# A change to a kernel

A Trainium2 kernel in raw Bass. Each change is traced through the code before it is run; then its result is given, and at the end why.

## The inputs

From the reference program:

~~~python
D_MODEL = 2048
BATCH = 1
SEQ = 256
DEPTH = 1
PLE_DIM = 256
MIX_WIDTH = D_MODEL
LRU_WIDTH = MIX_WIDTH // 2
LRU_BLOCKS = 16
LRU_BLOCK_DIM = LRU_WIDTH // LRU_BLOCKS
CONV_WIDTH = 4
LRU_C = 8.0
HEAD_DIM = 64
N_HEADS = (MIX_WIDTH - LRU_WIDTH) // HEAD_DIM
N_KV = 4
HEADS_PER_KV = N_HEADS // N_KV
KV_W = N_KV * HEAD_DIM
CMP_LEN = 32
CMP_STRIDE = 16
CMP_HIDDEN = 256
SEL_BLOCK = 64
N_SELECT = 16
N_LOCAL_FORCED = 2
WINDOW = 512
Q_BLOCK = 128
SEL_Q_CHUNK = 32
N_BUCKETS = 32
MAX_DISTANCE = 128
D_FF = 4 * D_MODEL
NORM_EPS = 1e-6
NEG_INF = -1e30
FORCE_SCORE = 1e4
IN_SIZES = (LRU_WIDTH, LRU_WIDTH, N_HEADS * HEAD_DIM, KV_W, KV_W, KV_W, KV_W, KV_W, KV_W, 3 * N_HEADS)
IN_DIM = sum(IN_SIZES)
SPLIT_POINTS = tuple(int(v) for v in np.cumsum(IN_SIZES)[:-1])
DEPTH_2 = 2
CTX_LEN = 256
GRID_W = 64
D_MIX = D_MODEL
ATT_WIDTH = D_MIX // 2
POOL_WIDTH = D_MIX // 4
CONV_WIDTH_2 = D_MIX - ATT_WIDTH - POOL_WIDTH
ATT_HEADS = 8
ATT_HD = ATT_WIDTH // (2 * ATT_HEADS)
def setup_inputs(seed=0):
    out = dict(first_inputs(seed))
    for name, value in second_inputs(seed + 1).items():
        if name != "x":
            out[name + "_2"] = value
    return out
def setup_inputs(seed=0):
    import zlib
    import numpy as np
    out = dict(_drawn_inputs(seed))
    spreads = {}
    factors = {'lru_ba': 8.0,
     'lru_bx': 8.0,
     'cmp_pe_k': 5.624,
     'b_mod_2': 5.995,
     'norm_g_2': 6.825,
     'lambda_q1_2': 8.0,
     'lambda_k1_2': 7.837,
     'lambda_q2_2': 64.0,
     'lambda_k2_2': 64.0,
     'subln_g_2': 22.844,
     'pool_scale_2': 8.0,
     'b_dw_2': 55.855,
     'conv_ln_g_2': 39.476,
     'conv_ln_b_2': 64.0}
    for name, (base, spread) in spreads.items():
        noise = np.random.default_rng([zlib.crc32(name.encode()), seed]).standard_normal(out[name].shape)
        drawn = base * np.exp(spread * noise) if base else spread * noise
        out[name] = jnp.asarray(drawn.astype(out[name].dtype))
    for name, factor in factors.items():
        out[name] = (out[name] * factor).astype(out[name].dtype)
    return out
~~~

## The kernel

This version passes the check below. Parts that the changes do not touch are left out, as marked.

~~~python
from contextlib import ExitStack
import numpy as np
import concourse.bass as bass
from concourse import mybir
F32 = mybir.dt.float32
F32R = mybir.dt.float32r
ALU = mybir.AluOpType
ACT = mybir.ActivationFunctionType
AX = mybir.AxisListType
P = 128
SEQ = 256
TB = SEQ // P
D = 2048
KT = D // P
# ... lines 15 to 28 left out
TAPS = 31
MODCH = 3 * D // CH
VEC_TILES = 5
C_MIXPRE, C_MLPPRE, C_GLRU, C_GNSA, C_NG2, C_CONVW, C_CONVB, C_LAM = 0, 16, 32, 40, 48, 80, 112, 120
C_BA, C_BX, C_PSCALE, C_BDW, C_LNG, C_LNB, C_C, C_CCTX = 128, 136, 144, 152, 160, 168, 176, 192
C_BMOD, C_PEK, C_PEV = 256, 352, 368
# ... lines 35 to 65 left out
def build(nc, I, out):
    ctx = ExitStack()
    with ctx:
# ... lines 69 to 85 left out
        cols = sb("cols", [P, VEC_TILES * P])
# ... lines 87 to 95 left out
        ax_hi = sb("ax_hi", [P, KT, SEQ], F32R)
        ax_lo = sb("ax_lo", [P, KT, SEQ], F32R)
        with ExitStack() as st:
# ... lines 99 to 102 left out
            yb = sb("yb", [P, 2 * TB, D], F32, st)
            tmp = sb("tmp", [P, 4, 2, SEQ], F32, st)
            zst = sb("zst", [P, 2, 2 * TB, CH], F32, st)
# ... lines 106 to 118 left out
        with ExitStack() as st:
            zu = sb("zu", [P, TB, LRU], F32, st)
            zg = sb("zg", [P, TB, LRU], F32, st)
            uT = sb("uT", [P, 8, SEQ + 3], F32, st)
            gT = sb("gT", [P, 8, SEQ], F32, st)
            xc = sb("xc", [P, 8, SEQ], F32, st)
            rT = sb("rT", [P, 8, SEQ], F32, st)
            igT = sb("igT", [P, 8, SEQ], F32, st)
            aT = sb("aT", [P, 8, SEQ], F32, st)
            thT = sb("thT", [P, 8, SEQ], F32, st)
            wabd = sb("wabd", [P, 8, P], F32, st)
            wxbd = sb("wxbd", [P, 8, P], F32, st)
            spt = sb("spt", [P, 8, 8], F32, st)
            rsb = sb("rsb", [P, SEQ], F32, st)
        with ExitStack() as st:
# ... lines 134 to 148 left out
            G = sb("G", [P, 16, HANKEL], F32, st)
# ... lines 150 to 156 left out
        with ExitStack() as st:
# ... lines 158 to 162 left out
            rope = sb("rope", [P, 2, TB, 64], F32, st)
# ... lines 164 to 166 left out
            subg = sb("subg", [P, P], F32, st)
# ... lines 168 to 187 left out
        ps = ctx.enter_context(nc.psum_tensor("ps", [P, 8, CH], F32))
# ... lines 189 to 230 left out
        def after(name, what):
            i = [ph.name for ph in PH].index(name) + 1
            return (PH[i].count if i < len(PH) else {"s0": s, "c0": c, "z0": zc})[what]
        xa, xb = yb[:, 0:TB], yb[:, TB:2 * TB]
        PREPS = [
            dict(name="mix1", src=h, kt=KT, rms=True, mat=eye, xn=xb, hi=ax_hi, lo=ax_lo, off=0, tmp=tmp,
                 scale=lambda k: cols[:, C_MIXPRE + k:C_MIXPRE + k + 1], shift=None, units=0),
            dict(name="nsa", src=o1, kt=8, rms=True, mat=flip,
                 xn=kdup[:, :, :, :, :].rearrange("p b g d n -> p b (g d n)"), hi=ax_hi, lo=ax_lo, off=8,
                 tmp=sc[:, 0:2].rearrange("p a b c -> p (a b) c").rearrange("p (s two) c -> p s two c", two=2),
                 scale=lambda k: cols[:, C_GNSA + k:C_GNSA + k + 1], shift=None, units=after("in1g", "s0")),
            dict(name="mlp", src=h, kt=KT, rms=True, mat=eye, xn=xb, hi=ax_hi, lo=ax_lo, off=0, tmp=tmp,
                 scale=lambda k: cols[:, C_MLPPRE + k:C_MLPPRE + k + 1], shift=None, units=after("out1", "s0")),
            dict(name="ple", src=h, kt=KT, rms=False, mat=eye, xn=h, hi=ax_hi, lo=ax_lo, off=0, tmp=tmp,
                 scale=lambda k: ones[:, 0:1], shift=None, units=after("mlp", "s0")),
        ]
        for l in range(2):
            for sm in range(2):
                PREPS.append(dict(
                    name=f"m2_{l}{sm}", src=(h if sm == 0 else (xa if l == 0 else xb)), kt=KT, rms=True, mat=eye,
                    xn=((xb if l == 0 else xa) if sm == 0 else (xa if l == 0 else xb)), junk=zst[:, sm].rearrange("p a b -> p (a b)"), hi=(ax_hi, ay_hi)[sm], lo=(ax_lo, ay_lo)[sm], off=0, tmp=tmp,
                    scale=lambda k, l=l, sm=sm: modc[:, l, sm, 1, k:k + 1],
# ... lines 253 to 264 left out
        acc_out = sem("acc_out")
# ... lines 266 to 271 left out
        stage = sem("stage")
# ... lines 273 to 275 left out
        class Chain:
            def __init__(self, eng, name):
                self.eng, self.sem, self.n = eng, sem(name), 0
            def __call__(self, ins):
                self.n += 1
# ... lines 281 to 289 stand in the diff
            for i in range(peel):
                body(i, i % 2)
            pairs = (n - peel) // 2
            if pairs > 1:
                with eng.Fori(0, pairs) as p:
# ... lines 295 to 308 left out
        def z_stored(eng, chunks):
            for zp in range(2):
                eng.wait_ge(z_out[zp], 16 * ((chunks + 1 - zp) // 2))
# ... lines 312 to 320 left out
        def ev(name):
            if name not in one_shot:
                one_shot[name] = sem(name)
            return one_shot[name]
# ... lines 325 to 340 left out
        def _(sp):
# ... lines 342 to 391 left out
            for b in range(TB):
                sp.wait_ge(ev("fin_ready"), b + 1)
                sp.dma_start(out[0, b * P:b * P + P, :], yb[:, b]).then_inc(ev("out_done"), 16)
            sp.wait_ge(ev("out_done"), 16 * TB)
        @block.tensor
        def _(pe):
            mm = nc.tensor.matmul
            def prep(name, groups=None):
# ... lines 400 to 402 left out
                else:
                    pe.wait_ge(ev("post_done"), 4)
                for g in groups or range(pr["kt"] // 2):
# ... lines 406 to 408 left out
                    for k in range(2):
                        for b in range(TB):
                            src = pr["xn"][:, b, (2 * g + k) * P:(2 * g + k) * P + P]
                            dst = ps[:, 4 + g % 4, (k * TB + b) * P:(k * TB + b + 1) * P]
# ... lines 413 to 417 left out
            def unit(ph, sbase, i, odd, u, A, banks, width=CH, ready=None):
                pe.wait_ge(lo_ready, i * UPC + (sbase + u + 1))
                for k in range(UK):
                    kk = UK * u + k
                    for b, bank in enumerate(banks):
                        hi_, lo_ = A[b // TB]
                        tt = slice((b % TB) * P, (b % TB) * P + P)
                        dst = ps[:, bank, 0:width]
# ... lines 426 to 432 left out
            def gemm(name, A, fresh=None, turn=None):
                ph = BY[name]
                def body(i, odd):
                    if is0(i):
                        pe.wait_ge(acc_out, ph.c0)
                    else:
                        pe.wait_ge(acc_out, i + (ph.c0 - 1))
# ... lines 440 to 448 left out
            def mod_products(l, m_, units):
# ... lines 450 to 453 left out
                for u in units:
                    pe.wait_ge(raw_in[u], 16 * (ph.r0 // 4 + m_ + 1))
                    for k in range(UK):
                        ins = mm(ps[32 * k:32 * k + 32, 7, :], cvec[:, UK * u + k, :], raw[:, u, k],
                                 start=(u == 0), stop=(u == UPC - 1))
                    ins.then_inc(plain_used, 1)
            def mod_total(l, m_, modp):
                pe.wait_ge(ev("mod_part"), MODCH * l + m_ + 1)
                mm(ps[0:2, 7, :], sel[:, :], modp[:, :], start=True, stop=True).then_inc(ev("mod_sum"), 1)
            AX_, AY_ = (ax_hi, ax_lo), (ay_hi, ay_lo)
# ... lines 464 to 468 left out
            mm(ps[0:16, 6, :], relb[:, :], onehot[:, :], start=True, stop=True).then_inc(ev("bias_psum"), 1)
# ... lines 470 to 474 left out
            for src, b0, loaded in ((zu, 0, "lru_in"), (zg, 4, "lru_in2")):
                pe.wait_ge(ev(loaded), 16)
                for j in range(8):
                    for b in range(TB):
# ... lines 479 to 494 stand in the diff
            pe.wait_ge(ev("nsa_in"), 32)
            for j in range(8):
                for b in range(TB):
                    ins = mm(ps[:, j // 2, ((j % 2) * TB + b) * P:((j % 2) * TB + b + 1) * P],
                             zq[:, b, j * P:j * P + P], flip[:, :], start=True, stop=True)
            ins.then_inc(ev("nsa_qT"), 1)
            for b in range(TB):
                ins = mm(ps[:, 4, b * GATES:b * GATES + GATES], flip[:, :], zgt[:, b, :], start=True, stop=True)
# ... lines 503 to 539 left out
            for n in range(len(BATCH) + 3):
                if n < len(BATCH):
# ... lines 542 to 545 left out
                    for r_ in range(4):
# ... lines 547 to 553 left out
                        dst = ps[:, 2 * (n % 2) + r_ % 2, (r_ // 2) * nk:(r_ // 2 + 1) * nk]
# ... lines 555 to 605 left out
            def quarter(q, first):
                for j in range(8):
# ... lines 608 to 611 left out
                    for u in range(UPC):
# ... lines 613 to 621 left out
                        for k in range(UK):
                            kk = UK * u + k
                            for b in range(TB):
                                hi_, lo_ = AX_ if j < 4 else AY_
                                tt = slice(b * P, b * P + P)
                                dst = ps[:, ((ph.c0 + j) % 2) * 2 + b, :]
# ... lines 628 to 654 left out
            for l in range(2):
# ... lines 656 to 692 left out
                DB = DBATCH[l]
# ... lines 694 to 740 left out
                T = nq * P
# ... lines 742 to 776 left out
        def _(act):
# ... lines 778 to 799 left out
            def split(ph, sbase, i, u, width=CH, mult=1, rmult=1, rbase=None):
# ... lines 801 to 803 left out
                A(whi[:, u % 2, :, 0:width], raw[:, u, :, 0:width], ACT.Copy).then_inc(hi_ready, 1)
# ... lines 805 to 808 left out
            def gemm(name, gate=False, pre=False, turn=None):
# ... lines 810 to 818 left out
                def sigmoid(i, odd):
# ... lines 820 to 824 left out
                    A(zst[:, (ph.c0 + odd) % 2, 0:TB], acc(ph, odd), ACT.Sigmoid).then_inc(acc_out, 1)
# ... lines 826 to 828 left out
            def post(n, src, count):
                act.wait_ge(acc_out, count)
# ... lines 831 to 834 left out
            def mod_part(l, m_, modp):
                act.wait_ge(plain_used, BY[f"mod{l}"].p0 + UPC * (m_ + 1))
                A(modp[:, :], ps[:, 7, :], ACT.Copy).then_inc(ev("mod_part"), 1)
            def mod_row(l, m_, modst):
# ... lines 839 to 842 left out
                A(modst[:, m_ % 2, :], ps[0:2, 7, :], ACT.Copy).then_inc(ev("mod_row"), 1)
# ... lines 844 to 870 left out
            for dst, src in small:
                act.dma_start(dst, src).then_inc(const_in, 16)
# ... lines 873 to 878 left out
            for j, c0_ in enumerate((C_C, C_CCTX)):
                ins = A(cvec[:, :, j], cols[:, c0_:c0_ + KT], ACT.Silu)
            ins.then_inc(ev("cvec_ready"), 1)
            act.wait_ge(ev("lam_dot"), 1)
            A(lams[:, :, :], lams[:, :, :], ACT.Exp).then_inc(ev("lam_exp"), 1)
# ... lines 884 to 889 left out
            z_stored(act, 2 * LRU // CH)
            act.dma_start(zu[:, :, :], z1v[:, :, 0:LRU]).then_inc(ev("lru_in"), 16)
            act.dma_start(zg[:, :, :], z1v[:, :, LRU:2 * LRU]).then_inc(ev("lru_in2"), 16)
            z_stored(act, after("in1g", "z0"))
# ... lines 894 to 897 left out
            A(gT[:, :, :].rearrange("p a b -> p (a b)"), ps[:, 4:8, :].rearrange("p a b -> p (a b)"),
              ACT.Gelu_apprx_tanh).then_inc(ev("gT_ready"), 1)
            lam = cols[:, C_LAM:C_LAM + 8]
# ... lines 901 to 925 stand in the diff
            act.wait_ge(ev("nsa_kv"), 16)
            k4 = lambda b, i: zkv[:, b, i].rearrange("p (g d) -> p g d", d=64)
            for b in range(TB):
                for i, src in enumerate((0, 1, 2, 4)):
                    A(kdup[:, b, 4 * i:4 * i + 4, 0, :], k4(b, src), ACT.Copy).then_inc(ev("nsa_dup"), 1)
            act.wait_ge(ev("nsa_gr"), 1)
            A(gsig[:, :, :], ps[:, 4, 0:TB * GATES].rearrange("p (b n) -> p b n", b=TB), ACT.Sigmoid).then_inc(ev("nsa_gs"), 1)
            act.wait_ge(plain_used, BY["cmp"].p0 + 4)
            A(hg[:, :, :, :].rearrange("p a b c -> p (a b) c"), ps[:, 0:4, 0:60], ACT.Gelu_apprx_tanh).then_inc(ev("cmp_g"), 1)
            for n in range(len(BATCH) + 3):
                if n and n % 2 == 0 and n <= 2 * MODCH:
                    mod_row(0, n // 2 - 1, modst_a)
                if n < len(BATCH):
# ... lines 939 to 943 left out
                    for r_ in range(4):
                        ins = A(sc[:, n % 3, r_, 0:nk], sc[:, n % 3, r_, 0:nk], ACT.Exp, bias=sst[:, n % 4, 0, r_:r_ + 1],
                                accum_out=sst[:, n % 4, 1, r_:r_ + 1])
                    ins.then_inc(ev("S_exp"), 1)
                if 2 <= n < len(BATCH) + 2:
# ... lines 949 to 954 left out
                    if att == 0:
                        A(PT[0:NCMP, 0:4, :].rearrange("p a b -> p (a b)"), ps[0:NCMP, 4, :], ACT.Copy).then_inc(ev("S_PT"), 1)
                    else:
                        A(PT[:, 0:nq_, :].rearrange("p (x y) b -> p x (y b)", y=4), ps[:, 4:4 + nq_ // 4, :],
                          ACT.Copy).then_inc(ev("S_PT"), 1)
# ... lines 960 to 972 left out
            def hT_part(q, j):
                act.wait_ge(hT_psum, q * 4 + (j + 1))
                A(ay_hi[:, UK * j:UK * j + UK, :].rearrange("p (a b) c -> p a (b c)", b=2), ps[:, 4 + 2 * (j % 2):6 + 2 * (j % 2), :],
                  ACT.Copy).then_inc(hT_hi, 1)
            def quarter(q, first):
                for j in range(8):
                    for u in range(UPC):
# ... lines 980 to 983 left out
                        A(whi[:, u % 2], raw[:, u], ACT.Copy).then_inc(hi_ready, 1)
# ... lines 985 to 990 left out
            post(1, yb, after("mlp", "c0"))
# ... lines 992 to 994 left out
            for l in range(2):
                nq = 4 if l == 0 else 2
                T = nq * P
                presplit("in2_0" if l == 0 else "in2_1q")
# ... lines 999 to 1004 left out
                    prep("m2_01")
                for nm in (["in2_0"] if l == 0 else ["in2_1q", "in2_1kv", "in2_1r"]):
                    gemm(nm, pre=(nm in ("in2_0", "in2_1q")), turn="m2_11" if nm == "in2_1q" else None)
                boundary(act, 1)
                z2v = z2[l].rearrange("(b p) n -> p b n", p=P)
                z_stored(act, after(nm, "z0") - 1)
                for i, nm in enumerate(("k_cos", "k_sin")):
                    act.dma_start(rope[:, i, :, :], I[nm].rearrange("(b p) n -> p b n", p=P)).then_inc(ev("d_q"), 16)
                act.dma_start(q2[:, 0:nq, :], z2v[:, 0:nq, 0:1024]).then_inc(ev("d_q"), 16)
                act.dma_start(q2T[:, :, :].rearrange("p a b -> p (a b)").rearrange("p (b n) -> p b n", b=4)[:, 0:nq, :],
                              z2v[:, 0:nq, 5120:6144]).then_inc(ev("c_in0"), 16)
                act.dma_start(k2[:, :, :], z2v[:, :, 1024:2048]).then_inc(ev("d_k"), 16)
                act.dma_start(v2[:, :, :], z2v[:, :, 2048:3072]).then_inc(ev("d_in"), 16)
                g1 = I["subln_g_2"][l]
                act.dma_start(subg[:, :], bass.AP(g1.tensor, g1.offset, [[0, P], [1, P]])).then_inc(ev("d_in"), 16)
                for n in range(8):
                    act.wait_ge(ev("c_T0"), 8 * l + n + 1)
                    A(k2T[:, n, 0:T], ps[:, n, 0:T], ACT.Copy if n < 4 else ACT.Sigmoid).then_inc(ev("c_copy0"), 1)
                for n in range(0, 16, 2):
# ... lines 1024 to 1026 left out
                    A((q2T, k2T)[n // 8][:, n % 8, 0:nb * P], ps[:, n % 4, 0:nb * P], ACT.Copy).then_inc(ev("d_Tc"), 1)
                DB = DBATCH[l]
                base = len(DBATCH[0]) * l
                for n in range(len(DB) + 4):
                    if l == 0 and n and n % 2 == 0 and n <= 2 * MODCH:
                        mod_row(1, n // 2 - 1, modst_b)
                    if n < len(DB):
# ... lines 1034 to 1038 left out
                        for c_ in range(2):
                            ins = A(e2[:, n % 3, c_, 0:nk], ps[:, 2 * (n % 2) + c_, 0:nk], ACT.Exp, scale=0.125,
                                    bias=st2[:, n % 4, c_:c_ + 1], accum_out=st2[:, n % 4, 2 + c_:3 + c_])
                        ins.then_inc(ev("d_exp"), 1)
                    if 2 <= n < len(DB) + 2:
# ... lines 1044 to 1049 left out
                        A(a2T[:, b_ % 2, 0:nk], ps[:, 4 + b_ % 2, 0:nk], ACT.Copy).then_inc(ev("d_aTc"), 1)
                    if n >= 4:
                        b, hd = DB[n - 4]
                        act.wait_ge(ev("d_o"), base + n - 3)
                        link(A(unread, q2[:, b, hd * P:hd * P + P], ACT.Square,
# ... lines 1055 to 1057 left out
                        A(k2[:, 0:nq, :], k2[:, 0:nq, :], ACT.Silu).then_inc(ev("d_silu"), 1)
                    if l == 0 and n < 2 * MODCH and n % 2:
                        mod_part(1, n // 2, modp_b)
                A(ss2[:, 0:nq * H2], ss2[:, 0:nq * H2], ACT.Sqrt, bias=epsc[:, 0:1], scale=1.0 / P).then_inc(ev("d_sqrt"), 1)
                act.wait_ge(ev("d_pv"), base + len(DB))
                act.dma_start(zp_[:, 0:nq, 0:CH], z2v[:, 0:nq, 4096:4608]).then_inc(ev("c_zu"), 16)
                act.dma_start(zp_[:, 0:nq, CH:2 * CH], z2v[:, 0:nq, 4608:5120]).then_inc(ev("c_zg"), 16)
                z_stored(act, after("in2_0" if l == 0 else "in2_1r", "z0"))
                act.dma_start(zc_[:, 0:nq, :], z2v[:, 0:nq, 6144:6656]).then_inc(ev("c_zc"), 16)
                act.dma_start(rcn[:, :, :].rearrange("p g t -> p (g t)"), bass.AP(
                    I["k_rcount"].tensor, I["k_rcount"].offset, [[0, P], [1, 4 * SEQ]])).then_inc(ev("c_in"), 16)
                act.dma_start(wpl[:, :, :], I["w_pool_2"][l].rearrange("g c d -> c g d")).then_inc(ev("c_in"), 16)
                for hd in range(H2):
                    act.wait_ge(ev("d_yT"), 8 * l + hd + 1)
                    if l == 0:
                        A(q2T[:, hd, SEQ:2 * SEQ], ps[:, hd, SEQ:2 * SEQ], ACT.Copy).then_inc(ev("d_yTc"), 1)
                    A(ax_hi[:, hd, :], ps[:, hd, 0:SEQ], ACT.Copy).then_inc(ev("y_hi"), 1)
                boundary(act, 1)
                for n in range(12):
# ... lines 1077 to 1079 left out
                    if n < 4:
                        if n == 0:
                            act.wait_ge(ev("pads"), l + 1)
                        A(up[:, g, 0:nq // 2, 8:8 + SEQ], src.rearrange("p (s t) -> p s t", t=SEQ), ACT.Copy)\
# ... lines 1084 to 1088 left out
                A(av[:, :, 0:T], bv[:, :, 0:T], ACT.Square).then_inc(ev("c_sq"), 1)
                act.wait_ge(ev("c_s2"), l + 1)
                A(lnr[:, 1, 0:T], ps[:, 5, 0:T], ACT.Sqrt, bias=epsc[:, 0:1], scale=1.0 / 512).then_inc(ev("c_sd"), 1)
# ... lines 1092 to 1098 left out
                A(ax_hi[:, 8:12, :], gp[:, :, 0:SEQ], ACT.Copy).then_inc(ev("y_hi"), 1)
                for g in range(4):
                    act.wait_ge(ev("c_y"), 4 * l + g + 1)
                    A(ax_hi[:, 12 + g, :], gc[:, g, 0:SEQ], ACT.Copy).then_inc(ev("y_hi"), 1)
                boundary(act, 1)
                if l == 0:
                    for i in range(2):
                        act.dma_start(yb[:, 2 + i].rearrange("p (k t) -> p k t", t=SEQ), yT_d[:, 8 * i:8 * i + 8, :])                            .then_inc(ev(f"yT_in{i}"), 16)
                presplit(f"out2_{l}")
                if l == 0:
                    for u in range(UPC):
                        act.wait_ge(ev(f"yT_in{u // 2}"), 16)
                        A(ay_hi[:, UK * u:UK * u + UK, :].rearrange("p k t -> p (k t)"),
                          yb[:, 2 + u // 2, (u % 2) * 1024:(u % 2) * 1024 + 1024], ACT.Copy).then_inc(ev("yT_hi"), 1)
# ... lines 1113 to 1119 left out
        def _(dve):
# ... lines 1121 to 1145 left out
            def low(ph, i, u):
                dve.wait_ge(hi_ready, i * UPC + (ph.s0 + u + 1))
                V.tensor_tensor(wlo[:, u % 2, :, 0:ph.width], raw[:, u, :, 0:ph.width],
                                f32v(whi[:, u % 2, :, 0:ph.width]), ALU.subtract).then_inc(lo_ready, 1)
# ... lines 1150 to 1164 left out
            def evac_z(ph, i, odd):
                dve.wait_ge(unit_used, i * UPC + (ph.s0 + UPC))
                zp = (ph.z0 + odd) % 2
                if not (isinstance(i, int) and ph.z0 + i < 2):
                    dve.wait_ge(z_out[zp], i * 8 + 8 * (ph.z0 - zp))
                V.tensor_copy(zst[:, zp, 0:ph.ntb, 0:ph.width], acc(ph, odd)).then_inc(acc_out, 1)
            def evac_y(ph, i, odd):
                dve.wait_ge(unit_used, i * UPC + (ph.s0 + UPC))
                V.tensor_copy(yb[:, 0:ph.ntb, ocols(i)], acc(ph, odd)).then_inc(acc_out, 1)
            def evac_res(ph, i, odd):
# ... lines 1175 to 1179 left out
                ins.then_inc(acc_out, 1)
                dve.wait_ge(acc_out, i + (ph.c0 + 1))
# ... lines 1182 to 1184 left out
            def evac_gate(ph, i, odd):
                dve.wait_ge(acc_out, i + (ph.c0 + 1))
                sg = zst[:, (ph.c0 + odd) % 2, 0:TB]
                link(V.tensor_tensor(sg, sg, xb[:, :, ocols(i)], ALU.mult))
                V.tensor_tensor(h[:, :, ocols(i)], h[:, :, ocols(i)], sg, ALU.add).then_inc(gate_mul, 1)
            def post(n):
                gb = zst[:, 0].rearrange("p a b -> p (a b)")
                dve.wait_ge(ev("gb_in"), 16 * (n + 1))
                for b in range(TB):
# ... lines 1194 to 1197 left out
                    V.tensor_tensor(h[:, b], h[:, b], yb[:, b], ALU.add).then_inc(ev("post_done"), 1)
# ... lines 1199 to 1203 left out
            dve.nop().then_inc(acc_out, 1)
            dve.wait_ge(ev("vec_T"), 1)
            V.tensor_copy(cols[:, 0:512], ps[:, 4, :]).then_inc(ev("vec_cols"), 1)
            V.tensor_copy(cols[:, 512:640], ps[:, 5, 0:P]).then_inc(ev("vec_cols"), 1)
# ... lines 1208 to 1211 left out
            V.tensor_reduce(lams[:, :, :], lamt[:, :, :, :], AX.X, ALU.add).then_inc(ev("lam_dot"), 1)
            dve.wait_ge(ev("lam_exp"), 1)
            link(V.tensor_tensor(lamc[:, :], lams[:, :, 0], lams[:, :, 1], ALU.subtract))
            for l in range(2):
                V.tensor_scalar(lamc[:, l:l + 1], lamc[:, l:l + 1], LAM_INIT[l], None, ALU.add).then_inc(ev("lam_ready"), 1)
# ... lines 1217 to 1223 left out
            V.memset(wabd[:, :, :], 0.0).then_inc(ev("bd_zero"), 1)
            V.memset(wxbd[:, :, :], 0.0).then_inc(ev("bd_zero"), 1)
            V.memset(uT[:, :, 0:3], 0.0).then_inc(ev("uT_pad"), 1)
            dve.wait_ge(ev("lru_T"), 1)
# ... lines 1228 to 1245 stand in the diff
            link(V.tensor_scalar(spt[:, 4, :], spt[:, 3, :], 0.0, None, ALU.is_equal))
            link(V.tensor_tensor(spt[:, 3, :], spt[:, 3, :], spt[:, 4, :], ALU.add))
            link(V.reciprocal(spt[:, 3, :], spt[:, 3, :]))
            link(V.tensor_tensor(spt[:, 2, :], spt[:, 2, :], spt[:, 3, :], ALU.mult))
            link(V.tensor_tensor(spt[:, 2, :], spt[:, 2, :], spt[:, 4, :], ALU.add))
            link(V.tensor_tensor(spt[:, 2, :], spt[:, 2, :], spt[:, 1, :], ALU.mult))
            link(V.tensor_scalar(spt[:, 7, :], cols[:, C_LAM:C_LAM + 8], -1.0, 0.0, ALU.mult, ALU.max))
# ... lines 1253 to 1280 stand in the diff
                for i, src in enumerate((0, 1, 2, 4)):
                    V.tensor_copy(kdup[:, b, 4 * i:4 * i + 4, 1, :], zkv[:, b, src].rearrange("p (g d) -> p g d", d=64))\
                        .then_inc(ev("nsa_dup2"), 1)
            dve.wait_ge(ev("nsa_qT"), 1)
            V.tensor_copy(qT[:, :, :].rearrange("p (a b) t -> p a (b t)", b=2), ps[:, 0:4, :]).then_inc(ev("nsa_qc"), 1)
            for half in range(2):
# ... lines 1287 to 1289 left out
                if half == 0:
                    dve.wait_ge(ev("nsa_kc"), 1)
                    for kv in range(2):
                        for e in range(2):
                            rows = slice(64 * e, 64 * e + 64)
                            kt_ = kT[rows, 4 * kv:4 * kv + 4, e:SEQ]
                            src = bass.AP(kt_.tensor, kt_.offset, [list(kt_.ap[0]), [2, 16], [SEQ, 4], [16, NCMP]])
                            cb = (C_PEK, C_PEV)[kv]
                            pe_ = cols[rows, cb:cb + 16].unsqueeze(2).unsqueeze(3).broadcast_to([64, 16, 4, NCMP])
                            V.tensor_tensor(blk[rows, kv].rearrange("p m (g n) -> p m g n", g=4), src, pe_, ALU.add)\
# ... lines 1300 to 1303 left out
            for n in range(len(BATCH) + 3):
                if n < len(BATCH):
# ... lines 1306 to 1313 left out
                    for e in range(2):
                        bias = G[:, 4 * g + e:4 * g + 4:2, u0:u0 + step * (nk - 1) + 1:step]
# ... lines 1316 to 1323 left out
                if n >= 3:
# ... lines 1325 to 1337 left out
                    for r_ in range(4):
# ... lines 1339 to 1343 left out
                        else:
                            ins = V.scalar_tensor_tensor(out=oc, in0=pv, scalar=w, in1=oc, op0=ALU.mult, op1=ALU.add)
# ... lines 1346 to 1350 left out
            boundary(dve, 2)
            presplit("mlp")
            post(0)
# ... lines 1354 to 1361 stand in the diff
                                ps[:, 4 + 2 * (j % 2):6 + 2 * (j % 2), :],
                                f32v(ay_hi[:, UK * j:UK * j + UK, :]).rearrange("p (a b) c -> p a (b c)", b=2),
                                ALU.subtract).then_inc(hT_lo, 1)
            def evac_mlp(q, j, first=False):
                dve.wait_ge(unit_used, q * 32 + (ph.s0 + 4 * j + 4))
                src = ps[:, ((ph.c0 + j) % 2) * 2:((ph.c0 + j) % 2) * 2 + TB, :]
                if j < 4:
                    if j >= 2:
                        dve.wait_ge(hT_psum, q * 4 + (j - 1))
                    V.tensor_scalar(zst[:, (ph.c0 + j) % 2, 0:TB], src, 0.0, None, ALU.max).then_inc(acc_out, 1)
# ... lines 1372 to 1378 stand in the diff
                        if not (first and j == 0 and u < 2):
                            dve.wait_ge(hi_ready, q * 32 + (ph.s0 + 4 * j + u + 1))
# ... lines 1381 to 1390 stand in the diff
            boundary(dve, 2)
            post(1)
            dve.wait_ge(ev("pT_psum"), 1)
# ... lines 1394 to 1396 left out
            for n in range(4):
                dve.wait_ge(plain_used, ph.p0 + n + 1)
                V.tensor_copy(xb[:, :, n * CH:n * CH + CH], ps[:, ((ph.c0 + n) % 2) * 2:((ph.c0 + n) % 2) * 2 + TB, :])\
                    .then_inc(acc_out, 1)
            gemm("gate", evac_gate)
            boundary(dve, 2)
            for l in range(2):
                nq = 4 if l == 0 else 2
                ns = nq // 2
                T = nq * P
                presplit("in2_0" if l == 0 else "in2_1q")
                dve.wait_ge(ev("mod_T"), l + 1)
                mt = ps[:, 0, 0:64].rearrange("p (s w k) -> p s w k", s=2, w=2)
                for sm in range(2):
                    b0 = C_BMOD + 48 * l
                    V.tensor_tensor(modc[:, l, sm, 0, :], mt[:, sm, 0, :], cols[:, b0:b0 + KT], ALU.add)
                    link(V.scalar_tensor_tensor(out=modc[:, l, sm, 1, :], in0=mt[:, sm, 1, :], scalar=1.0,
                                                in1=cols[:, b0 + KT:b0 + 2 * KT], op0=ALU.add, op1=ALU.add))
# ... lines 1415 to 1428 left out
                for src in (q2, k2):
                    if src is q2:
                        dve.wait_ge(ev("d_q"), 48 * (l + 1))
# ... lines 1432 to 1436 left out
                    for b in range(TB):
# ... lines 1438 to 1450 left out
                        V.tensor_tensor(src[:, b, :], src[:, b, :], rtmp, ALU.add).then_inc(ev("d_rope"), 3)
                        nr_ += 3
                def conv_tap(tap):
                    if tap:
                        dve.wait_ge(ev("c_tap"), TAPS * l + tap)
                    for g in range(4):
                        w = cols[:, C_DW + P * l + 4 * tap + g:C_DW + P * l + 4 * tap + g + 1]
                        src = uc[:, g, 0:ns, tap:tap + SEQ]
                        dst = bv[:, g, 0:T].rearrange("p (s t) -> p s t", t=SEQ)
# ... lines 1460 to 1471 left out
                DB = DBATCH[l]
                base = len(DBATCH[0]) * l
                tap, per = 0, -(-TAPS // len(DB))
# ... lines 1475 to 1546 left out
                for g in range(4):
                    V.tensor_tensor(bv[:, g, 0:T], bv[:, g, 0:T], lnr[:, 0, 0:T], ALU.subtract).then_inc(ev("c_mu"), 1)
# ... lines 1549 to 1563 left out
                if l == 0:
                    for u in range(UPC):
                        dve.wait_ge(ev("yT_hi"), u + 1)
                        V.tensor_tensor(ay_lo[:, UK * u:UK * u + UK, :].rearrange("p k t -> p (k t)"),
                                        yb[:, 2 + u // 2, (u % 2) * 1024:(u % 2) * 1024 + 1024],
                                        f32v(ay_hi[:, UK * u:UK * u + UK, :]).rearrange("p k t -> p (k t)"),
                                        ALU.subtract).then_inc(ev("yT_lo"), 1)
# ... lines 1571 to 1587 left out
        def _(pool):
# ... lines 1589 to 1591 left out
            def prep(name):
                pr = PR[name]
                for g in range(pr["kt"] // 2):
                    k = pr["off"] + 2 * g
                    pool.wait_ge(a_hi, pr["t0"] + g + 1)
                    nc.gpsimd.tensor_tensor(pr["lo"][:, k:k + 2, :], pr["tmp"][:, g % 4], f32v(pr["hi"][:, k:k + 2, :]),
                                            ALU.subtract).then_inc(a_lo, 1)
            def store_z(name):
                ph = BY[name]
                z = zdst[name].rearrange("(b p) n -> p b n", p=P)
                def body(i, odd):
                    pool.wait_ge(acc_out, i + (ph.c0 + 1))
# ... lines 1604 to 1617 left out
            for dst, src in ((h[:, :, :], I["x"][0].rearrange("(b p) n -> p b n", p=P)),
                             (eye[:, :], I["k_eye"]), (flip[:, :], I["k_flip"]), (onehot[:, :], I["k_onehot"]),
                             (sel[:, :], I["k_sel"]), (anyc[:, :], I["k_anyc"])):
                dma(dst, src).then_inc(ev("h_in"), 16)
            for i, nm in enumerate(("lambda_q1_2", "lambda_k1_2", "lambda_q2_2", "lambda_k2_2")):
                a = I[nm]
                dma(lamr[:, :, i, :], bass.AP(a.tensor, a.offset, [[0, P], [64, 2], [1, 64]])).then_inc(ev("h_in"), 16)
            pool.wait_ge(ev("bias_row"), 1)
            dma(bias_d, crow[:, :]).then_inc(ev("bias_out"), 16)
            pool.wait_ge(ev("bias_out"), 16)
            boundary(pool, 3)
# ... lines 1629 to 1635 stand in the diff
                v = I[nm][0].rearrange("(j e) i o -> e i j o", e=2)
                for e in range(2):
                    dma(t_[64 * e:64 * e + 64, :, 64 * e:64 * e + 64], v[e]).then_inc(ev("lru_w"), 16)
            boundary(pool, 3)
            for dst, src in ((w2k[:, :, 0, :], "cmp_w2_k"), (w2k[:, :, 1, :], "cmp_w2_k"), (w2v[:, :, :], "cmp_w2_v")):
                dma(dst, I[src][0].rearrange("(h p) n -> p h n", p=P)).then_inc(ev("nsa_w2"), 16)
# ... lines 1642 to 1651 left out
            def quarter(q):
                for j in range(4):
                    pool.wait_ge(acc_out, q * 8 + (ph.c0 + j + 1))
# ... lines 1655 to 1664 left out
            for l in range(2):
                nq = 4 if l == 0 else 2
                T = nq * P
                if l == 0:
                    dma(xa, I["ctx_2"][0].rearrange("(b p) n -> p b n", p=P)).then_inc(ev("ctx_in"), 16)
                prep(f"m2_{l}0")
# ... lines 1671 to 1677 stand in the diff
                def gate():
                    pool.wait_ge(ev("d_in"), 32 * (l + 1))
                    pool.wait_ge(ev("d_silu"), l + 1)
# ... lines 1681 to 1728 left out
~~~

## The check

Each version is built for the chip and then run in the instruction-level simulator with its race detector on. The run must end, and the outputs must be finite and agree with the reference within bounds. A version can fail by a data race, a semaphore race, a deadlock, NaN or inf, wrong values, a read of memory that it has not written, or a refusal by the build. The simulator fills memory that was never written with NaN and refuses most reads of bytes that still belong to an earlier tile.

## Change 1, to the kernel above

~~~diff
--- before.py
+++ after.py
@@ -281,9 +281,9 @@
                 ins.then_inc(self.sem, 1)
                 self.eng.wait_ge(self.sem, self.n)
         NSTAGE = [0] * 4
-        def boundary(eng, e):
+        def boundary(eng, e, drain=True):
             NSTAGE[e] += 1
-            eng.drain().then_inc(stage, 1)
+            (eng.drain() if drain else eng.nop()).then_inc(stage, 1)
             eng.wait_ge(stage, 4 * NSTAGE[e])
         def run_chunks(eng, n, body, peel=1):
             peel = min(peel, n)
@@ -479,16 +479,18 @@
                         ins = nc.tensor.transpose(ps[:, b0 + j // 2, ((j % 2) * TB + b) * P:((j % 2) * TB + b + 1) * P],
                                                   src[:, b, j * P:j * P + P], eye[:, :])
                 ins.then_inc(ev("lru_T"), 1)
-            pe.wait_ge(ev("xc_ready"), 1)
             pe.wait_ge(ev("gT_ready"), 1)
             pe.wait_ge(ev("lru_w"), 64)
-            for w, b0 in ((wabd, 0), (wxbd, 4)):
-                for j in range(8):
-                    ins = mm(ps[:, b0 + j // 2, (j % 2) * SEQ:(j % 2) * SEQ + SEQ], w[:, j, :], xc[:, j, :],
-                             start=True, stop=True)
-                ins.then_inc(ev("lru_gates"), 1)
-            pe.wait_ge(ev("lru_ysq"), 1)
+            for hf in range(2):
+                pe.wait_ge(ev("xc_ready"), hf + 1)
+                for w, b0 in ((wabd, 0), (wxbd, 4)):
+                    for j in range(4 * hf, 4 * hf + 4):
+                        ins = mm(ps[:, b0 + j // 2, (j % 2) * SEQ:(j % 2) * SEQ + SEQ], w[:, j, :], xc[:, j, :],
+                                 start=True, stop=True)
+                    ins.then_inc(ev("lru_gates"), 1)
             for j in range(8):
+                if j % 4 == 0:
+                    pe.wait_ge(ev("lru_ysq"), j // 4 + 1)
                 ins = mm(ps[:, 0, 0:SEQ], ones[:, :], aT[:, j, :], start=(j == 0), stop=(j == 7))
             ins.then_inc(ev("lru_ss"), 1)
             boundary(pe, 0)
@@ -901,25 +903,30 @@
             link(A(spt[:, 0, :], lam, ACT.Abs))
             link(A(spt[:, 1, :], spt[:, 0, :], ACT.Exp, scale=-1.0))
             A(spt[:, 2, :], spt[:, 1, :], ACT.Ln, bias=1.0).then_inc(ev("lru_ln"), 1)
-            act.wait_ge(ev("lru_gates"), 2)
-            for dst, b0, cb in ((rT, 0, C_BA), (igT, 4, C_BX)):
-                for j in range(8):
-                    A(dst[:, j, :], ps[:, b0 + j // 2, (j % 2) * SEQ:(j % 2) * SEQ + SEQ], ACT.Sigmoid,
-                      bias=cols[:, cb + j:cb + j + 1]).then_inc(ev("lru_sig"), 1)
+            halves = [slice(0, 4), slice(4, 8)]
+            for hf in range(2):
+                for i, (dst, b0, cb) in enumerate(((rT, 0, C_BA), (igT, 4, C_BX))):
+                    act.wait_ge(ev("lru_gates"), 2 * hf + i + 1)
+                    for j in range(4 * hf, 4 * hf + 4):
+                        A(dst[:, j, :], ps[:, b0 + j // 2, (j % 2) * SEQ:(j % 2) * SEQ + SEQ], ACT.Sigmoid,
+                          bias=cols[:, cb + j:cb + j + 1]).then_inc(ev("lru_sig"), 1)
             act.wait_ge(ev("lru_sig"), 16)
             act.wait_ge(ev("lru_sp"), 1)
-            for j in range(8):
-                A(aT[:, j, :], rT[:, j, :], ACT.Exp, scale=spt[:, 5, j:j + 1]).then_inc(ev("lru_exp"), 1)
-            for j in range(8):
-                A(thT[:, j, :], rT[:, j, :], ACT.Tanh, scale=spt[:, 6, j:j + 1]).then_inc(ev("lru_exp"), 1)
-            act.wait_ge(ev("lru_q"), 1)
-            A(thT[:, :, :], thT[:, :, :], ACT.Sqrt).then_inc(ev("lru_sqrt"), 1)
-            act.wait_ge(ev("lru_y"), 1)
-            A(aT[:, :, :], xc[:, :, :], ACT.Square).then_inc(ev("lru_ysq"), 1)
+            for hf in range(2):
+                for dst, f, cb in ((aT, ACT.Exp, 5), (thT, ACT.Tanh, 6)):
+                    for j in range(4 * hf, 4 * hf + 4):
+                        A(dst[:, j, :], rT[:, j, :], f, scale=spt[:, cb, j:j + 1]).then_inc(ev("lru_exp"), 1)
+            for hf, hs in enumerate(halves):
+                act.wait_ge(ev("lru_q"), hf + 1)
+                A(thT[:, hs, :], thT[:, hs, :], ACT.Sqrt).then_inc(ev("lru_sqrt"), 1)
+            for hf, hs in enumerate(halves):
+                act.wait_ge(ev("lru_y"), hf + 1)
+                A(aT[:, hs, :], xc[:, hs, :], ACT.Square).then_inc(ev("lru_ysq"), 1)
             act.wait_ge(ev("lru_ss"), 1)
             A(rsb[:, :], ps[:, 0, 0:SEQ], ACT.Sqrt, bias=epsc[:, 0:1], scale=1.0 / LRU).then_inc(ev("lru_rms"), 1)
-            act.wait_ge(ev("lru_yn"), 8)
-            A(ax_hi[:, 0:8, :], thT[:, :, :], ACT.Copy).then_inc(ev("lru_hi"), 1)
+            for hf, hs in enumerate(halves):
+                act.wait_ge(ev("lru_yn"), 4 * hf + 4)
+                A(ax_hi[:, hs, :], thT[:, hs, :], ACT.Copy).then_inc(ev("lru_hi"), 1)
             boundary(act, 1)
             act.dma_start(G[:, :, :], bass.AP(bias_d.tensor, bias_d.offset, [[1, P], [CH, 16], [1, HANKEL]]))\
                 .then_inc(ev("nsa_G"), 16)
@@ -1228,18 +1235,20 @@
             link(V.tensor_copy(uT[:, :, 3:3 + SEQ].rearrange("p (a b) t -> p a b t", b=2),
                                ps[:, 0:4, :].rearrange("p a (b t) -> p a b t", b=2)))
             dve.wait_ge(ev("uT_pad"), 1)
-            for tap in range(4):
-                for j in range(8):
-                    w = cols[:, C_CONVW + 8 * tap + j:C_CONVW + 8 * tap + j + 1]
-                    if tap == 0:
-                        ins = V.tensor_scalar(xc[:, j, :], uT[:, j, 0:SEQ], w, cols[:, C_CONVB + j:C_CONVB + j + 1],
-                                              ALU.mult, ALU.add)
-                    else:
-                        ins = V.scalar_tensor_tensor(out=xc[:, j, :], in0=uT[:, j, tap:tap + SEQ], scalar=w,
-                                                     in1=xc[:, j, :], op0=ALU.mult, op1=ALU.add)
-                if tap < 3:
-                    link(ins)
-            ins.then_inc(ev("xc_ready"), 1)
+            halves = [slice(0, 4), slice(4, 8)]
+            for hf in range(2):
+                for tap in range(4):
+                    for j in range(4 * hf, 4 * hf + 4):
+                        w = cols[:, C_CONVW + 8 * tap + j:C_CONVW + 8 * tap + j + 1]
+                        if tap == 0:
+                            ins = V.tensor_scalar(xc[:, j, :], uT[:, j, 0:SEQ], w, cols[:, C_CONVB + j:C_CONVB + j + 1],
+                                                  ALU.mult, ALU.add)
+                        else:
+                            ins = V.scalar_tensor_tensor(out=xc[:, j, :], in0=uT[:, j, tap:tap + SEQ], scalar=w,
+                                                         in1=xc[:, j, :], op0=ALU.mult, op1=ALU.add)
+                    if tap < 3:
+                        link(ins)
+                ins.then_inc(ev("xc_ready"), 1)
             dve.wait_ge(ev("lru_ln"), 1)
             link(V.tensor_scalar(spt[:, 3, :], spt[:, 1, :], 1.0, None, ALU.add))
             link(V.tensor_scalar(spt[:, 3, :], spt[:, 3, :], 1.0, None, ALU.subtract))
@@ -1253,28 +1262,33 @@
             link(V.tensor_tensor(spt[:, 7, :], spt[:, 7, :], spt[:, 2, :], ALU.add))
             link(V.tensor_scalar(spt[:, 5, :], spt[:, 7, :], -8.0, None, ALU.mult))
             V.tensor_scalar(spt[:, 6, :], spt[:, 7, :], 8.0, None, ALU.mult).then_inc(ev("lru_sp"), 1)
-            dve.wait_ge(ev("lru_sig"), 16)
-            link(V.tensor_tensor(igT[:, :, :], igT[:, :, :], xc[:, :, :], ALU.mult))
-            dve.wait_ge(ev("lru_exp"), 16)
-            link(V.tensor_tensor(rT[:, :, :], aT[:, :, :], aT[:, :, :], ALU.mult))
-            V.scalar_tensor_tensor(out=thT[:, :, :], in0=rT[:, :, :], scalar=1.0, in1=thT[:, :, :],
-                                   op0=ALU.add, op1=ALU.mult).then_inc(ev("lru_q"), 1)
-            dve.wait_ge(ev("lru_sqrt"), 1)
-            link(V.tensor_tensor(thT[:, :, :], thT[:, :, :], igT[:, :, :], ALU.mult))
-            for j in range(8):
-                ins = V.tensor_tensor_scan(rT[:, j, :], aT[:, j, :], thT[:, j, :], 0.0, ALU.mult, ALU.add)
+            for hf, hs in enumerate(halves):
+                dve.wait_ge(ev("lru_sig"), 8 * hf + 8)
+                ins = V.tensor_tensor(igT[:, hs, :], igT[:, hs, :], xc[:, hs, :], ALU.mult)
             link(ins)
+            for hf, hs in enumerate(halves):
+                dve.wait_ge(ev("lru_exp"), 8 * hf + 8)
+                link(V.tensor_tensor(rT[:, hs, :], aT[:, hs, :], aT[:, hs, :], ALU.mult))
+                V.scalar_tensor_tensor(out=thT[:, hs, :], in0=rT[:, hs, :], scalar=1.0, in1=thT[:, hs, :],
+                                       op0=ALU.add, op1=ALU.mult).then_inc(ev("lru_q"), 1)
             dve.wait_ge(ev("gT_ready"), 1)
-            dve.wait_ge(ev("lru_gates"), 2)
-            V.tensor_tensor(xc[:, :, :], rT[:, :, :], gT[:, :, :], ALU.mult).then_inc(ev("lru_y"), 1)
+            dve.wait_ge(ev("lru_gates"), 4)
+            for hf, hs in enumerate(halves):
+                dve.wait_ge(ev("lru_sqrt"), hf + 1)
+                link(V.tensor_tensor(thT[:, hs, :], thT[:, hs, :], igT[:, hs, :], ALU.mult))
+                for j in range(4 * hf, 4 * hf + 4):
+                    ins = V.tensor_tensor_scan(rT[:, j, :], aT[:, j, :], thT[:, j, :], 0.0, ALU.mult, ALU.add)
+                link(ins)
+                V.tensor_tensor(xc[:, hs, :], rT[:, hs, :], gT[:, hs, :], ALU.mult).then_inc(ev("lru_y"), 1)
             dve.wait_ge(ev("lru_rms"), 1)
-            dve.wait_ge(ev("lru_y"), 1)
+            dve.wait_ge(ev("lru_y"), 2)
             link(V.reciprocal(rsb[:, :], rsb[:, :]))
             for j in range(8):
                 V.scalar_tensor_tensor(out=thT[:, j, :], in0=xc[:, j, :], scalar=cols[:, C_GLRU + j:C_GLRU + j + 1],
                                        in1=rsb[:, :], op0=ALU.mult, op1=ALU.mult).then_inc(ev("lru_yn"), 1)
-            dve.wait_ge(ev("lru_hi"), 1)
-            V.tensor_tensor(ax_lo[:, 0:8, :], thT[:, :, :], f32v(ax_hi[:, 0:8, :]), ALU.subtract).then_inc(ev("lru_lo"), 1)
+            for hf, hs in enumerate(halves):
+                dve.wait_ge(ev("lru_hi"), hf + 1)
+                V.tensor_tensor(ax_lo[:, hs, :], thT[:, hs, :], f32v(ax_hi[:, hs, :]), ALU.subtract).then_inc(ev("lru_lo"), 1)
             boundary(dve, 2)
             dve.wait_ge(ev("nsa_kv"), 16)
             for b in range(TB):
@@ -1354,8 +1368,6 @@
             norm("mlp")
             prep("mlp")
             ph = BY["mlp"]
-            dve.wait_ge(ev("post_done"), 2)
-            link(V.memset(yb[:, 0:TB, :], 0.0))
             def hT_part(q, j):
                 dve.wait_ge(hT_hi, q * 4 + (j + 1))
                 V.tensor_tensor(ay_lo[:, UK * j:UK * j + UK, :].rearrange("p (a b) c -> p a (b c)", b=2),
@@ -1372,7 +1384,10 @@
                 else:
                     dve.wait_ge(acc_out, q * 8 + (ph.c0 + j))
                     dst = yb[:, 0:TB, (j - 4) * CH:(j - 3) * CH]
-                    V.tensor_tensor(dst, src, dst, ALU.add).then_inc(acc_out, 1)
+                    if first:
+                        V.tensor_copy(dst, src).then_inc(acc_out, 1)
+                    else:
+                        V.tensor_tensor(dst, src, dst, ALU.add).then_inc(acc_out, 1)
             def quarter(q, first):
                 for j in range(8):
                     for u in range(UPC):
@@ -1381,10 +1396,10 @@
                             V.tensor_tensor(wlo[:, u % 2], raw[:, u], f32v(whi[:, u % 2]), ALU.subtract)\
                                 .then_inc(lo_ready, 1)
                         if u == 1 and j >= 1:
-                            evac_mlp(q, j - 1)
+                            evac_mlp(q, j - 1, first)
                     if 1 <= j <= 4:
                         hT_part(q, j - 1)
-                evac_mlp(q, 7)
+                evac_mlp(q, 7, first)
             quarter(0, True)
             with dve.Fori(1, FF_Q) as q:
                 quarter(q, False)
@@ -1629,7 +1644,7 @@
             prep("mix1")
             store_z("in1")
             store_z("in1g")
-            boundary(pool, 3)
+            boundary(pool, 3, drain=False)
             z1v = z1.rearrange("(b p) n -> p b n", p=P)
             pool.wait_ge(ev("bd_zero"), 2)
             for t_, nm in ((wabd, "lru_wa"), (wxbd, "lru_wx")):
@@ -1671,7 +1686,7 @@
                 prep(f"m2_{l}1")
                 for nm in (["in2_0"] if l == 0 else ["in2_1q", "in2_1kv", "in2_1r"]):
                     store_z(nm)
-                boundary(pool, 3)
+                boundary(pool, 3, drain=False)
                 z2v = z2[l].rearrange("(b p) n -> p b n", p=P)
                 pool.wait_ge(ev("d_Tc"), 16 * (l + 1))
                 dma(k2[:, 0:nq, :], z2v[:, 0:nq, 3072:4096]).then_inc(ev("gatt_in"), 16)
~~~

### Trace

1. Hunks in order.
 - `boundary` gains `drain=True`; a false value puts the `stage` increment on a nop.
 - PE: the LRU gate matmuls (banks 0-7) run in two halves of `xc`; `xc_ready` goes to 2, `lru_gates` to 4, `lru_ysq` to 2.
 - ACT: sigmoids, Exp/Tanh, Sqrt, Square and the copy into `ax_hi` are halved.
 - DVE: conv taps halved, with `xc_ready` per half.
 - DVE: the `igT`, `rT`, `thT`, `xc`, `ax_lo` work is halved; `lru_q`, `lru_y`, `lru_lo` count 2.
 - MLP: the `yb[:, 0:TB]` memset and its `post_done` wait go; the first quarter copies instead of adding, through a `first` argument.
 - Pool: two boundaries use the nop.

2. Nop boundary. The Trainium skill's PSUM page says a sequencer nop waits only for earlier instructions to be dispatched, so its increment is no completion signal. Can a Pool `tensor_tensor` of `prep("mix1")` still read `tmp` when later tiles reuse those bytes? Between it and the nop stand `store_z("in1")` and `store_z("in1g")`, each passing `pool.wait_ge(acc_out, i + (ph.c0 + 1))`. Those increments come from `evac_z`, after `unit_used`, after PE matmuls on `ax_lo`. Each Pool subtract carries `.then_inc(a_lo, 1)`. The PE wait on `a_lo` is left out, but without it the matmuls would be unordered with the writes of `ax_lo` whatever the boundary did, since they precede it. So the subtracts have completed before the last `acc_out` that Pool waits on. The sequencer reaches the nop after that wait.

3. DMA stores from `zst` at the same boundary. Did the drain hold them? The page describes drain as waiting for the engine to go idle; a DMA's landing is told by its own semaphore. ACT uses `z_stored` on `z_out` before loading `zu` and again before Gelu. DVE's lines just before its `wabd` memsets are left out. Conv does not start earlier through the halves: its first write still follows `lru_T`. The second use, after `prep("m2_l1")` and `store_z`, has the same shape: the last in2 phase's `acc_out` follows products of both prepared inputs. `stage` still takes four increments per boundary, and a nop with an increment is already used as `dve.nop().then_inc(acc_out, 1)`.

4. Conv halves. hf=0 runs taps 0-3 on j=0..3, `link` after taps 0-2, increment on tap 3, j=3: `xc_ready`=1. hf=1 does j=4..7: `xc_ready`=2. PE waits `hf + 1` and reads only `xc` j in its half, while DVE writes the other. The tap-3 increment sits on the last of four writes; the VectorE queue is strict FIFO, with the completion increment on the last. No byte overlaps.

5. Gate banks. hf=0 writes banks 0,1 (`lru_gates`=1), then 4,5 (=2); hf=1 writes 2,3 (=3), then 6,7 (=4). ACT waits `2 * hf + i + 1`: 1, 2, 3, 4, for exactly those banks. While ACT reads 0,1, PE can be in 4,5 or 2,3 or 6,7: no shared bank. Old contents: DVE's linked `uT` copy of banks 0-3 precedes any `xc_ready`, and the Gelu read of 4-7 is closed by `pe.wait_ge(ev("gT_ready"), 1)`.

6. Sigmoid counts. The order is now rT 0-3 (1-4), igT 0-3 (5-8), rT 4-7 (9-12), igT 4-7 (13-16). DVE waits 8 and 16, matching the `igT[:, hs, :]` it multiplies. Only the second multiply is linked; is the first complete when `thT * igT` reads it? The one linked follows it on the same FIFO queue, so waiting for the later completion covers it. ACT still waits 16 before reading `rT`.

7. Exp/Tanh. hf=0: aT 0-3 (1-4), thT 0-3 (5-8); hf=1 ends at 16. DVE at 8 overwrites `rT[:, 0:4]` and `thT[:, 0:4]`; ACT's readers of that `rT` are Exp and Tanh on j=0..3, all counted in the 8. ACT is then on j=4..7. At 16 the second half follows alike. `lru_q` becomes 1, 2; Sqrt waits 1, 2 on matching slices.

8. Scan stage. `lru_sqrt` 1 releases `thT[:, 0:4]`, linked, four scans, linked, then `xc[:, 0:4]`. Is PE done with `xc`? `dve.wait_ge(ev("lru_gates"), 4)` covers all gate products. `lru_y`=1 lets ACT write Square into `aT[:, 0:4]`; the scans reading it were linked before. DVE then scans `aT` 4-7, disjoint. Could the engines wait in a ring? DVE issues both `lru_q` steps before its first `lru_sqrt` wait, and ACT issues both Sqrts before its first `lru_y` wait: no ring.

9. Sum of squares. PE waits 1 at j=0, 2 at j=4, both on increments from ACT alone in order. Bank 0's sigmoid readers finished long before, since ACT waited `lru_sig` 16. One accumulation group, start at 0 and stop at 7, unchanged.

10. Normalise. DVE waits `lru_y` 2 and writes `thT[:, j]`, counts 1..8; ACT waits 4 then 8 and copies its half to `ax_hi` while DVE writes the other half. `lru_hi` 1, 2 meet `hf + 1`. `boundary(dve, 2)` then drains. Any later wait for `lru_lo` or `lru_hi` 1 in left-out lines comes after that boundary only if placed there; PE's own `boundary(pe, 0)` follows `lru_ss` directly, so its later work sees both halves done.

11. Removed memset. `evac_mlp` for j=4..7 writes columns 0, 512, 1024, 1536, each 512 wide: all 2048 of `yb[:, 0:TB]`. In q=0 `first` is True in both calls, `evac_mlp(q, j - 1, first)` and `evac_mlp(q, 7, first)`, so nothing reads the unzeroed bytes. In quarters q≥1 it adds: at q=1, j=4, `wait_ge(acc_out, 8 + c0 + 4)` exceeds the count c0+5 of the first copy, so the read follows the write. At q=0 the wait c0+4 closes on the j=3 evacuation.

12. The lost `post_done` wait. It had ordered `post(0)`'s reads of `yb` before the memset. The copy now comes after MLP matmuls whose input was prepared from `h`, itself produced by those adds; both the adds and the copy are also on DVE's FIFO. `evac_z` uses the same PSUM-to-SBUF fp32 copy form, with PSUM as its only tensor input, which is legal for VectorE. `first` was already a parameter; the loop passes False.

13. Weighing. The riskiest access is reuse of bytes after the nop boundary; `pool.wait_ge(acc_out, i + (ph.c0 + 1))` closes it for Pool's compute. Next is the early overwrite of `xc`, closed by the `lru_gates` 4 wait. No count, bank or first read came out wrong. The forecast is that the version passes; some doubt stays with the left-out store lines.

Verdict before the run: it passes the check (chance of passing: 88 in 100).

### Result

The version failed with a data race.

~~~text
RaceCondition: Single-core race (core 0)
WRITE(subg) without proper synchronization with prior op READ(zst) that updates z_out1 to 288, but this WRITE only waited on z_out1 >= 272. Both are SDMA packets (numbered per (queue, engine) ring, over the whole run, in the order their producers registered them): prior is packets on SWDGE queue 0 (qPoolDynamic) engines 0,1,2,3,4,5,6,7,8,9,10,11,12,13,14,15 (#94 on engine 0); current is packets on HWDGE queue of Activation (qActDynamicHW) engines 0,1,2,3,4,5,6,7,8,9,10,11,12,13,14,15 (#48 on engine 0): different DMA queues, and nothing but a waited semaphore orders packets across queues. Remed [cut]
Prior Instruction I-15497 :  PL DMACopy out=[dt.float32@z2_1_set:R[Pool_tmp_15495][[6656, 128], [851968, 2], [1, 512]], R64[Pool_bcreg1_lo:Pool_bcreg1_hi]] in=[dt.float32@zst_set+2048:[[4096, 128], [512, 2], [1, 512]], R64[Pool_bcreg1_lo:Pool_bcreg1_hi]] queue=qPoolDynamic mode=Copy oob_is_err=True cce_op=AluOpType.bypass single_packet=False ant_dge_precooked=False  update:S[z_out1]+=16
Current Instruction I-11739 : ACT DMACopy out=[dt.float32@subg_set:[[128, 128], [1, 128]]] in=[dt.float32@in_subln_g_2_dram_set+128:[[0, 128], [1, 128]]] queue=qActDynamicHW mode=Copy oob_is_err=True cce_op=AluOpType.bypass single_packet=False ant_dge_precooked=True  update:S[d_in]+=16
~~~

## Trying a fix

Pool's last `z2_1_set` store reads the `zst` half at +2048 and takes `z_out1` to 288; ACT's `subg` load, in reused bytes, had waited only for 272. The message is cut after "Remed". Recounted: that half's target is `16 * (chunks // 2)`; 288 means 36 chunks, while `z_stored(act, after(nm, "z0") - 1)` asks for 35, hence 272. It omits the last store, so `boundary(pool, 3)` had to cover that one. `drain=False` in the `l` loop set the fault off: step 3 followed compute through `acc_out`, but the store starts only after that wait. A repair must finish the last store's read before `stage` rises. Waiting in Pool covers every engine passing the boundary; removing ACT's `- 1` covers no other engine as it passes the boundary. At the LRU boundary ACT's full `z_stored` is printed later, and the run passed it.

~~~diff
--- before.py
+++ after.py
@@ -1687,4 +1687,5 @@
                 for nm in (["in2_0"] if l == 0 else ["in2_1q", "in2_1kv", "in2_1r"]):
                     store_z(nm)
+                z_stored(pool, after(nm, "z0"))
                 boundary(pool, 3, drain=False)
                 z2v = z2[l].rearrange("(b p) n -> p b n", p=P)
~~~

For `l` = 1, Pool waits for 288 on both `z_out` semaphores before its nop raises `stage`, so the `subg` write follows the last `zst` read. For `l` = 0 the same call covers its last store. All the awaited stores are already issued, so no ring of waits arises, and no SBUF is added. Remaining risk: left-out lines may have needed the drain for something else, or a later race was hidden. Chance of passing: 88 in 100.

The patched version passed the check.

The run confirms that Pool's own wait, with both nops kept, closes the race; the patched version was not run on a chip. The patch cures the fault but orders more than the reported pair needs: all engines at `stage` now wait for the last store. Whether another engine's reuse of the `zst` bytes needs that wait too depends on left-out lines. "A repair must finish" that read "before `stage` rises" is too strong: a full `z_stored` in ACT before the `subg` load would also order the reported pair.

## Why change 1 failed

The Trainium skill's DMA page gives the rule: the ordering that a kernel author has between two DMAs is the completion semaphore, and only its full count shows that the earlier one's data has landed. Before the change Pool's drain ordered this pair, in the checker at least. On a chip the load could replace bytes that the store has still to read, and `z2` could receive wrong values.

The trace in hindsight. Step 3 went wrong. It asked whether the drain held the `zst` stores, answered that a DMA's landing is told by its own semaphore, and then closed the second boundary with "the last in2 phase's `acc_out` follows products of both prepared inputs". That orders Pool's subtracts and says nothing of when a store finishes reading `zst`.

It evaluated no `z_out` wait at the second boundary, where ACT's carries a printed minus one and the full `z_stored` comes only after `d_pv`. The `subg` load stands between them, and `subg` is declared in a sibling `ExitStack` of the one holding `zst`. Step 13 repeated the gap by closing reuse only "for Pool's compute", though it left some doubt with the store lines. The patched version keeps the nop at both boundaries, so the nop itself was not a fault once the wait was complete.

To carry over. When a drain at a memory-reuse boundary becomes a nop, take each DMA that may still be reading or writing the old buffer and check that the new writer is ordered after that DMA's completion, as by a wait for its full semaphore count, in whichever engine the wait stands, working out any "minus one" in the wait. A DMA write that follows an earlier read in the same ring, one queue of one DMA engine, is ordered without such a wait.
